# A change to a kernel

A Trainium2 kernel in Tile for eight cores. Each change is traced through the code before it is run; then its result is given, and at the end why.

## The inputs

From the reference program:

~~~python
D_MODEL = 1024
BATCH = 1
SEQ = 1024
DEPTH = 1
N_NSA_HEADS = 8
N_KV_HEADS = 2
GQA_GROUP = N_NSA_HEADS // N_KV_HEADS
HEAD_DIM = 64
NSA_WIDTH = N_NSA_HEADS * HEAD_DIM
KV_WIDTH = N_KV_HEADS * HEAD_DIM
N_BRANCHES = 3
N_GATES = N_BRANCHES * N_NSA_HEADS
CMP_BLOCK = 32
CMP_STRIDE = 16
CMP_HIDDEN = 4 * HEAD_DIM
SLC_BLOCK = 64
SLC_TOPK = 16
N_LOCAL_BLOCKS = 2
WINDOW = 512
Q_BLOCK = 128
GMLP_WIDTH = D_MODEL - NSA_WIDTH
N_GMLP_GROUPS = 8
GMLP_GROUP_DIM = GMLP_WIDTH // N_GMLP_GROUPS
GMLP_CHUNK = 128
IN_WIDTH = NSA_WIDTH + 6 * KV_WIDTH + N_GATES + 2 * GMLP_WIDTH
D_FF = ((8 * D_MODEL + 3 * 256 - 1) // (3 * 256)) * 256
N_BUCKETS = 32
REL_MAX_DISTANCE = 128
RMS_EPS = 1e-6
LN_EPS = 1e-5
kernel_name = "nsa_gmlp_parallel_hybrid"
gather_blocks = jax.vmap(jax.vmap(lambda blocks, ix: blocks[ix]))
_drawn_inputs = setup_float32
def setup_float32(seed: int = 0) -> dict:
    key = jax.random.key(0)
    ks = jax.random.split(key, 20)
    f32 = jnp.float32
    L = DEPTH
    def nrm(k, shape, scale):
        return jax.random.normal(k, shape, f32) * scale
    def gain(k, shape):
        return 1.0 + 0.05 * jax.random.normal(k, shape, f32)
    return {
        "x": nrm(ks[0], (BATCH, SEQ, D_MODEL), 1.0),
        "rel_bias": nrm(ks[1], (N_BUCKETS, N_NSA_HEADS), 0.5),
        "norm_mix_pre": gain(ks[2], (L, D_MODEL)),
        "norm_mix_post": gain(ks[3], (L, D_MODEL)),
        "norm_ffn_pre": gain(ks[4], (L, D_MODEL)),
        "norm_ffn_post": gain(ks[5], (L, D_MODEL)),
        "w_in": nrm(ks[6], (L, D_MODEL, IN_WIDTH), D_MODEL ** -0.5),
        "cmp_pos_k": nrm(ks[7], (L, CMP_BLOCK, HEAD_DIM), 0.1),
        "cmp_w1_k": nrm(ks[8], (L, CMP_BLOCK * HEAD_DIM, CMP_HIDDEN), (CMP_BLOCK * HEAD_DIM) ** -0.5),
        "cmp_w2_k": nrm(ks[9], (L, CMP_HIDDEN, HEAD_DIM), CMP_HIDDEN ** -0.5),
        "cmp_pos_v": nrm(ks[10], (L, CMP_BLOCK, HEAD_DIM), 0.1),
        "cmp_w1_v": nrm(ks[11], (L, CMP_BLOCK * HEAD_DIM, CMP_HIDDEN), (CMP_BLOCK * HEAD_DIM) ** -0.5),
        "cmp_w2_v": nrm(ks[12], (L, CMP_HIDDEN, HEAD_DIM), CMP_HIDDEN ** -0.5),
        "gmlp_ln_g": gain(ks[13], (L, GMLP_WIDTH)),
        "gmlp_ln_b": nrm(ks[14], (L, GMLP_WIDTH), 0.02),
        "gmlp_w_s": nrm(ks[15], (L, N_GMLP_GROUPS, GMLP_CHUNK, GMLP_CHUNK), GMLP_CHUNK ** -0.5),
        "gmlp_b_s": gain(ks[16], (L, N_GMLP_GROUPS, GMLP_CHUNK)),
        "w_out": nrm(ks[17], (L, D_MODEL, D_MODEL), D_MODEL ** -0.5),
        "w_gate_up": nrm(ks[18], (L, D_MODEL, 2 * D_FF), D_MODEL ** -0.5),
        "w_down": nrm(ks[19], (L, D_FF, D_MODEL), D_FF ** -0.5),
    }
def setup_float32(seed=0):
    import zlib
    import numpy as np
    out = dict(_drawn_inputs(seed))
    spreads = {}
    factors = {'cmp_pos_k': 8.0, 'gmlp_ln_b': 6.888}
    for name, (base, spread) in spreads.items():
        noise = np.random.default_rng([zlib.crc32(name.encode()), seed]).standard_normal(out[name].shape)
        drawn = base * np.exp(spread * noise) if base else spread * noise
        out[name] = jnp.asarray(drawn.astype(out[name].dtype))
    for name, factor in factors.items():
        out[name] = (out[name] * factor).astype(out[name].dtype)
    return out
def setup_inputs():
    return {k: jnp.asarray(v).astype(jnp.bfloat16) for k, v in setup_float32(0).items()}
~~~

## The kernel

This version passes the check below.

~~~python
import math
import numpy as np
import ml_dtypes
import concourse.bass as bass
from concourse import mybir
ACT = mybir.ActivationFunctionType
OP = mybir.AluOpType
AX = mybir.AxisListType
BF = mybir.dt.bfloat16
F32 = mybir.dt.float32
PSUM = bass.MemoryType.PSUM
DRAM = bass.MemoryType.DRAM
ALL = [list(range(8))]
NEG = -1e30
def input_shard_spec():
    return {
        "x": (None, ("core_a", "core_b", "hbm"), None),
        "rel_bias": (None, ("core_a", "core_b", "hbm")),
    }
def _bucket(d):
    n = np.maximum(d, 0)
    nf = np.maximum(n, 16).astype(np.float32)
    large = 16 + (np.log(nf / np.float32(16)) / np.float32(math.log(8.0)) * np.float32(16)).astype(np.int32)
    return np.where(n < 16, n, np.minimum(large, 31))
def _consts():
    eye = np.eye(128, dtype=np.float32)
    anti63 = np.zeros((128, 64), np.float32)
    for p in range(63):
        anti63[p, 62 - p] = 1
    oh = np.zeros((128, 128), np.float32)
    b = _bucket(np.arange(128))
    for n in range(128):
        oh[b[n], n] += 1
        oh[31, n] -= 1
    oh[32] = 1
    ohr = oh[:, ::-1]
    misc = np.concatenate([eye, eye[:, ::-1], anti63, oh, ohr], 1).astype(ml_dtypes.bfloat16)
    e8 = np.zeros((8, 512), np.float32)
    for g in range(8):
        e8[g, g * 64:(g + 1) * 64] = 1
    return misc, e8.astype(ml_dtypes.bfloat16)
def kernel(tc, ins, outs):
    nc = tc.nc
    out = outs[0]
    V, S, G, T, SY = nc.vector, nc.scalar, nc.gpsimd, nc.tensor, nc.sync
    x_d = ins["x"][0]
    w_in = ins["w_in"][0]
    c_misc, c_e8 = _consts()
    misc_d = nc.inline_tensor(c_misc, "c_misc")
    e8_d = nc.inline_tensor(c_e8, "c_e8")
    with tc.sbuf_pool(name="sb", bufs=1) as P, tc.psum_pool(name="ps", bufs=2) as Q, \
            tc.tile_pool(name="dr", bufs=1, space=DRAM) as D, tc.manual_schedule():
        def sb(name, shape, dt=BF, **kw):
            return P.tile(shape, dt, name=name, **kw)
        def psA(dt=F32):
            return Q.tile([128, 1024], F32, name="psA", tag="A", bufs=2)
        def psB(shape=(128, 512), dt=F32, tag="B"):
            return Q.tile(list(shape), dt, name="ps" + tag, tag=tag, bufs=2)
        def mm(o, l, r, start=True, stop=True):
            return T.matmul(o, l, r, start=start, stop=stop)
        def load(dst, src, after=None, eng=SY):
            d = eng.dma_start(dst, src)
            if after is not None:
                tc.add_manual_dep(d.ins, after.ins.name,
                                  mybir.DependencyInfo(mybir.DependencyClass.Sync, mybir.DependencyReason.DATA),
                                  reason="bulk load behind an exchange")
            return d
        xt = sb("xt", [128, 1024])
        load(xt[:], x_d)
        misc = sb("misc", [128, 576])
        load(misc[:], misc_d[:], eng=S)
        nc.scalar.preload_act_table(ACT.Exp)
        ident, anti, anti63 = misc[:, 0:128], misc[:, 128:256], misc[0:63, 256:319]
        oh, ohr = misc[0:33, 320:448], misc[0:33, 448:576]
        tab = sb("tab", [32, 1])
        gp = sb("gp", [16, 128])
        load(gp[0:8, :], ins["norm_mix_pre"][0].rearrange("(k p) -> k p", p=128))
        load(gp[8:16, :], ins["norm_ffn_pre"][0].rearrange("(k p) -> k p", p=128))
        load(tab[:], ins["rel_bias"][:, :], eng=S)
        wA = sb("wA", [128, 8, 1304], tag="wA")
        wB = sb("wB", [128, 8, 1024], tag="wB")
        w_in3 = w_in.rearrange("(k p) c -> p k c", p=128)
        load(wA[:, :, 768:1152], w_in3[:, :, 768:1152])
        load(wA[:, :, 0:512], w_in3[:, :, 0:512])
        load(wA[:, :, 512:768], w_in3[:, :, 512:768])
        load(wA[:, :, 1152:1304], w_in3[:, :, 1152:1304])
        warm = sb("warm", [128, 128])
        V.memset(warm[:], 0.0)
        mhalf = sb("mhalf", [128, 1], F32)
        G.memset(mhalf[:], -0.5)
        tl = sb("tl", [33, 20])
        G.memset(tl[:], 0.0)
        G.memset(tl[32:33, 0:8], NEG)
        G.memset(tl[32:33, 19:20], NEG)
        edge = sb("edge", [128, 128])
        G.memset(edge[:], 0.0)
        G.affine_select(out=edge[:], in_=edge[:], pattern=[[-1, 128]], compare_op=OP.is_gt, fill=NEG, base=0,
                        channel_multiplier=1)
        def spin(n, ps):
            for _ in range(n):
                mm(ps[:, 0:512].rearrange("p (a b) -> p a b", a=4), warm[:], warm[:].unsqueeze(1).to_broadcast([128, 4, 128]))
        wps = psB(tag="V")
        spin(7, wps)
        junk = sb("junk", [128, 1024], tag="junk")
        ss = sb("ss", [128, 2], F32)
        S.activation(junk[:, 0:512], xt[:, 0:512], ACT.Square, accum_out=ss[:, 0:1])
        V.scalar_tensor_tensor(junk[:, 512:1024], xt[:, 512:1024], 1.0, xt[:, 512:1024], OP.mult, OP.mult,
                               accum_out=ss[:, 1:2])
        rs = sb("rs", [128, 1], F32)
        def rstd(dst, s2, eps=1e-6):
            V.scalar_tensor_tensor(dst, s2[:, 0:1], 1024 * eps, s2[:, 1:2], OP.add, OP.add)
            G.tensor_tensor(dst, dst, mhalf[:], OP.pow)
        rstd(rs[:], ss)
        pg = psB((128, 16), BF)
        T.transpose(pg[:], gp[:], ident[0:16, 0:16])
        g8 = sb("g8", [128, 16], F32)
        V.tensor_scalar(g8[:], pg[:], 32.0, None, OP.mult)
        xs = sb("xs", [128, 1024], tag="xs")
        V.tensor_scalar(xs[:], xt[:], rs[:], None, OP.mult)
        spin(3, wps)
        v2 = sb("v2", [128, 8, 134], tag="v2")
        G.memset(v2[:, :, 64:65], 1.0)
        G.memset(v2[:, :, 129:134], 1.0)
        vc = sb("vc", [63, 65])
        G.memset(vc[:, 64:65], 1.0)
        xT = sb("xT", [128, 8, 128], tag="xT")
        def transp(dst, src, gains):
            for h in range(2):
                pt = psB((128, 4, 128), BF, tag="BV"[h])
                for k in range(4):
                    T.transpose(pt[:, k, :], src[:, (h * 4 + k) * 128:(h * 4 + k + 1) * 128], ident)
                if h == 0:
                    V.tensor_tensor(dst[:, 0:4], pt[:], gains[:, 0:4].unsqueeze(2).to_broadcast([128, 4, 128]), OP.mult)
                else:
                    for k in range(4):
                        S.mul(dst[:, 4 + k, :], pt[:, k, :], gains[:, 4 + k:5 + k])
        transp(xT, xs, g8[:, 0:8])
        V.tensor_copy(tl[0:32, 8:9], tab[:])
        V.tensor_copy(tl[0:32, 18:19], tab[:])
        pw = psB(tag="B")
        mm(pw[0:16, 0:128], tl[:, 0:16], oh)
        mm(pw[32:36, 0:128], tl[:, 16:20], ohr)
        wfs = sb("wfs", [36, 128])
        V.tensor_copy(wfs[0:16], pw[0:16, 0:128])
        V.tensor_copy(wfs[32:36], pw[32:36, 0:128])
        wf = D.tile([16, 128], BF, name="wf")
        wr = D.tile([4, 128], BF, name="wr")
        SY.dma_start(wr[:], wfs[32:36])
        SY.dma_start(wf[:], wfs[0:16])
        hk = sb("hk", [128, 2, 128])
        SY.dma_start(hk[:, 0, :], bass.AP(wr.tensor, 256, [[1, 128], [1, 128]]))
        SY.dma_start(hk[:, 1, :], bass.AP(wr.tensor, 128, [[1, 128], [1, 128]]))
        cb = sb("cb", [63, 1024])
        SY.dma_start(cb[:], bass.AP(wf.tensor, 1, [[16, 63], [1, 1024]]))
        posr = sb("posr", [32, 128])
        load(posr[:, 0:64], ins["cmp_pos_k"][0], eng=S)
        load(posr[:, 64:128], ins["cmp_pos_v"][0], eng=S)
        bs = sb("bs", [8, 128])
        load(bs[:], ins["gmlp_b_s"][0], eng=S)
        e8 = sb("e8", [8, 512])
        load(e8[:], e8_d[:], eng=S)
        tq = sb("tq", [128, 8, 128], tag="h1a")
        tk = sb("tk", [128, 8, 128], tag="h1b")
        t2 = sb("t2", [128, 2, 8, 128], tag="t2")
        recQ = sb("recQ", [128, 2, 8, 128])
        recK = sb("recK", [128, 8, 128])
        c2 = sb("c2", [128, 2, 1040])
        rv = sb("rv", [128, 8, 134])
        lo, hi = slice(0, 64), slice(64, 128)
        V.memset(recQ[hi, 0], 0.0)
        V.memset(recQ[lo, 1], 0.0)
        spin(2, wps)
        pk = psB((128, 2, 128), tag="V")
        for t, c in enumerate((768, 1024)):
            for k in range(8):
                mm(pk[:, t, :], wA[:, k, c:c + 128], xT[:, k, :], k == 0, k == 7)
        ck = sb("ck", [128, 2, 128])
        V.tensor_copy(ck[:], pk[:])
        for t, dst in enumerate((lo, hi)):
            for g, src in enumerate((lo, hi)):
                V.tensor_copy(tk[dst, g * 4:g * 4 + 4, :], ck[src, t, :].unsqueeze(1).to_broadcast([64, 4, 128]))
        tq4 = tq[:].rearrange("p (t e) f -> p t e f", e=2)
        for t in range(2):
            pq = psA()[:, 0:256].rearrange("p (h f) -> p h f", h=2)
            for h in range(2):
                for k in range(8):
                    c = (t * 2 + h) * 128
                    mm(pq[:, h, :], wA[:, k, c:c + 128], xT[:, k, :], k == 0, k == 7)
            for e, src in enumerate((lo, hi)):
                for dst in (lo, hi):
                    o = tq4[dst, t * 2:t * 2 + 2, e, :]
                    if t:
                        S.mul(o, pq[src], 0.125)
                    else:
                        V.tensor_scalar(o, pq[src], 0.125, None, OP.mult)
        with tc.collective(replica_groups=ALL, shared_outs=[recQ[:], recK[:], c2[:], rv[:]], sems=3) as cc:
            n0 = cc.remote_dma_broadcast_einops(recK[:], tk[:], remote_sem=cc.sems[0], rearrange="R p S f -> S p R f")
            for br, rows in enumerate((lo, hi)):
                n0 += cc.remote_dma_broadcast_einops(recQ[rows, br], tq[rows], remote_sem=cc.sems[0],
                                                     rearrange="R p S f -> S p R f")
            pc = psB((128, 2, 128))
            for t, c in enumerate((512, 640)):
                for k in range(8):
                    mm(pc[:, t, :], wA[:, k, c:c + 128], xT[:, k, :], k == 0, k == 7)
            cv = sb("cv", [128, 2, 128])
            V.tensor_copy(cv[:], pc[:])
            for dst in (lo, hi):
                for g, src in enumerate((lo, hi)):
                    V.tensor_copy(t2[dst, :, g * 4:g * 4 + 4, :], cv[src].unsqueeze(2).to_broadcast([64, 2, 4, 128]))
            pv = psB((128, 2, 256), tag="V")
            for k in range(8):
                mm(pv[:, 0, 0:128], xT[:, k, :], wA[:, k, 896:1024], k == 0, k == 7)
            for k in range(8):
                mm(pv[:, 0, 128:256], xT[:, k, :], wA[:, k, 1152:1280], k == 0, k == 7)
            for k in range(8):
                mm(pv[:, 1, 0:24], xT[:, k, :], wA[:, k, 1280:1304], k == 0, k == 7)
            gt = sb("gt", [128, 24], F32)
            S.activation(gt[:], pv[:, 1, 0:24], ACT.Tanh, scale=0.5)
            for b in range(2):
                dst = v2[:, :, b * 65:b * 65 + 64].rearrange("p (g r) d -> p g r d", g=2)
                src = pv[:, 0, b * 128:(b + 1) * 128].rearrange("p (g d) -> p g d", g=2)
                for g in range(2):
                    S.copy(dst[:, g], src[:, g, :].unsqueeze(1).to_broadcast([128, 4, 64]))
            V.tensor_scalar(v2[:, :, 130:133], gt[:].rearrange("p (h b) -> p h b", b=3), 0.5, 0.5, OP.mult, OP.add)
            n1 = 0
            for half, off in ((lo, 16), (hi, 0)):
                for kv in range(2):
                    n1 += cc.remote_dma_broadcast_einops(
                        c2[half, kv, off:off + 1024].rearrange("p (r f) -> p r f", r=8), t2[half, kv],
                        remote_sem=cc.sems[1], rearrange="R p S f -> S p R f")
            n2 = cc.remote_dma_broadcast_einops(rv[:], v2[:], remote_sem=cc.sems[2], rearrange="R p S f -> S p R f")
            trig_c = cc.last_trigger
            cc.wait_inc(cc.sems[0], n0, acquire=[recQ[:], recK[:]])
            cc.wait_inc(cc.sems[1], n1, acquire=[c2[:]])
            cc.wait_inc(cc.sems[2], n2, acquire=[rv[:]])
        load(wB[:, :, 512:1024], w_in3[:, :, 1816:2328], trig_c)
        load(wB[:, :, 0:512], w_in3[:, :, 1304:1816], trig_c)
        lng = sb("lng", [128, 2, 512], tag="lng")
        load(lng[:, 0, :], ins["gmlp_ln_g"][0:1, :].partition_broadcast(128), trig_c)
        load(lng[:, 1, :], ins["gmlp_ln_b"][0:1, :].partition_broadcast(128), trig_c)
        w1 = {}
        w2 = {}
        for n in "kv":
            w1[n] = sb("w1" + n, [128, 16, 256], tag="w1" + n)
            src = ins["cmp_w1_" + n][0].rearrange("(b p d) h -> b d p h", b=2, p=16)
            for b in range(2):
                load(w1[n][b * 64:(b + 1) * 64], src[b], trig_c)
            w2[n] = sb("w2" + n, [128, 2, 64])
            load(w2[n][:], ins["cmp_w2_" + n][0].rearrange("(t p) d -> p t d", p=128), trig_c)
        wsr = sb("wsr", [128, 8, 128], tag="wsr")
        load(wsr[:], ins["gmlp_w_s"][0].rearrange("g t s -> t g s"), trig_c)
        wo = sb("wo", [128, 8, 1024], tag="wo")
        load(wo[:], ins["w_out"][0].rearrange("(k p) c -> p k c", p=128), trig_c)
        gpost = sb("gpost", [128, 2, 1024])
        load(gpost[:, 0, :], ins["norm_mix_post"][0:1, :].partition_broadcast(128), trig_c)
        load(gpost[:, 1, :], ins["norm_ffn_post"][0:1, :].partition_broadcast(128), trig_c)
        wgu = ins["w_gate_up"][0].rearrange("(k p) c -> p k c", p=128)
        FW = [512] * 5 + [256]
        wg, wu = [], []
        def load_gu(c, after):
            w = FW[c]
            wt = sb(f"wgu{c}", [128, 2, 8, w], tag=("wgu0", "wgu1", "wgu2", "wgu3", "wB", "w1v")[c])
            load(wt[:, 0], wgu[:, :, c * 512:c * 512 + w], after)
            load(wt[:, 1], wgu[:, :, 2816 + c * 512:2816 + c * 512 + w], after)
            wg.append(wt[:, 0])
            wu.append(wt[:, 1])
        for c in range(3):
            load_gu(c, trig_c)
        pp = psB((64, 64), BF)
        T.transpose(pp[:, 0:32], posr[:, 0:64], ident[0:32, 0:32])
        T.transpose(pp[:, 32:64], posr[:, 64:128], ident[0:32, 0:32])
        pos = sb("pos", [64, 2, 32])
        V.tensor_copy(pos[:], pp[:].rearrange("p (k f) -> p k f", k=2))
        zu = sb("zu", [128, 512], tag="ob1")
        zv = sb("zv", [128, 512], tag="ob0")
        gx = {}
        def gproj_a(c):
            pu = psB(tag="V")
            for k in range(8):
                mm(pu[:], xT[:, k, :], wB[:, k, c - 1304:c - 792], k == 0, k == 7)
            xu = sb(f"xu{c}", [128, 512], tag=f"sg{c > 1304}")
            sq = sb(f"xq{c}", [128, 512], F32, tag="junk" if c == 1304 else "xs")
            S.copy(xu[:], pu[:])
            S.activation(sq[:], pu[:], ACT.Square)
            G.tensor_scalar(sq[:], sq[:], 0.044715, 1.0, OP.mult, OP.add)
            G.tensor_tensor(sq[:], sq[:], xu[:], OP.mult)
            gx[c] = xu, sq
        def gproj_b(c):
            S.activation(gx[c][1][:], gx[c][1][:], ACT.Tanh, scale=math.sqrt(2 / math.pi))
        def gproj_c(c):
            xu, sq = gx[c]
            if c == 1304:
                V.scalar_tensor_tensor(zu[:], sq[:], 1.0, xu[:], OP.add, OP.mult)
                return
            V.scalar_tensor_tensor(sq[:], sq[:], 1.0, xu[:], OP.add, OP.mult)
            bst = sb("bst", [128, 6], F32)
            mv = sb("mv", [128, 2], F32)
            lr = sb("lr", [128, 1], F32)
            V.bn_stats(bst[:], sq[:])
            V.bn_aggr(mv[:], bst[:])
            G.tensor_scalar(lr[:], mv[:, 1:2], 4e-5, None, OP.add)
            G.tensor_tensor(lr[:], lr[:], mhalf[:], OP.pow)
            gx["ln"] = mv, lr
        def gproj_d():
            mv, lr = gx["ln"]
            sq = gx[1816][1]
            zn = sb("zn", [128, 512], tag="zn")
            V.tensor_scalar(zn[:], sq[:], mv[:, 0:1], lr[:], OP.subtract, OP.mult)
            G.tensor_tensor(zn[:], zn[:], lng[:, 0, :], OP.mult)
            G.tensor_tensor(zv[:], zn[:], lng[:, 1, :], OP.add)
        wsT = sb("wsT", [128, 8, 128])
        mixed = sb("mixed", [128, 1024], tag="h1b")
        mT = sb("mT", [128, 8, 128])
        def spatial_a():
            G.affine_select(out=wsr[:], in_=wsr[:], pattern=[[0, 8], [-1, 128]], compare_op=OP.is_ge, fill=0.0, base=0,
                            channel_multiplier=1)
        def spatial_a2():
            pws = psB((128, 8, 128), BF)
            for g in range(8):
                T.transpose(pws[:, g, :], wsr[:, g, :], ident)
            S.copy(wsT[:], pws[:])
        def spatial_b():
            psv = psB(tag="V")
            for g in range(8):
                sl = slice(g * 64, (g + 1) * 64)
                mm(psv[:, sl], wsT[:, g, :], zv[:, sl], True, False)
                mm(psv[:, sl], bs[:], e8[:, sl], False, True)
            V.scalar_tensor_tensor(mixed[:, 512:1024], psv[:], 0.5, zu[:], OP.mult, OP.mult)
        def spatial_c():
            pm = psB((128, 4, 128), BF, tag="V")
            for k in range(4):
                T.transpose(pm[:, k, :], mixed[:, 512 + k * 128:512 + (k + 1) * 128], ident)
            S.copy(mT[:, 4:8, :], pm[:])
        negm = sb("negm", [128, 3, 8], F32)
        kc = sb("kc", [64, 64])
        osw = sb("osw", [128, 8, 64], F32, tag="h1a")
        oc = sb("oc", [128, 8, 64], F32, tag="wsr")
        oall = sb("oall", [128, 8, 64])
        units = [(br, i) for i in (7, 6, 1, 0, 5, 4, 3, 2) for br in range(2)]
        P_, PT_, A_ = {}, {}, {}
        def count(u):
            br, i = u
            return i + 1 if br == 0 else min(i, 4) + 1
        def logits(u):
            br, i = u
            cnt = count(u)
            A = psA()
            near = min(2, cnt)
            def qk(n, start, stop):
                mm(A[:, n * 128:(n + 1) * 128], recQ[:, br, i, :], recK[:, i - n, :], start, stop)
            for n in range(2, cnt):
                cut = br == 1 and n == 4
                qk(n, True, not cut)
            if br == 1 and cnt == 5:
                mm(A[:, 512:640], edge[:], ident, False, True)
            mm(A[:, 0:near * 128], anti, hk[:, 0:near, :].rearrange("p n f -> p (n f)"), True, False)
            for n in range(near):
                qk(n, False, n == near - 1)
            A_[u] = A
        def rowmax(u):
            br, i = u
            V.tensor_reduce(negm[:, br, i:i + 1], A_[u][:, 0:count(u) * 128], AX.X, OP.max, negate=True)
        def expo(u):
            br, i = u
            cnt = count(u)
            P_[u] = sb(f"P{br}", [128, (8, 5)[br], 128], tag=f"P{br}", bufs=2)
            S.activation(P_[u][:, 0:cnt, :], A_[u][:, 0:cnt * 128].rearrange("p (n f) -> p n f", f=128), ACT.Exp,
                         bias=negm[:, br, i:i + 1])
        def flip(u):
            br, i = u
            cnt = count(u)
            tp = psB((128, 8, 128), BF)
            for n in range(cnt):
                T.transpose(tp[:, n, :], P_[u][:, n, :], ident)
            PT_[u] = sb(f"PT{br}", [128, (8, 5)[br], 128], tag=f"PT{br}", bufs=2)
            (S.copy if br == 0 else V.tensor_copy)(PT_[u][:, 0:cnt, :], tp[:, 0:cnt, :])
        av = {}
        def avs(u):
            br, i = u
            if i % 2 and br == 0:
                av[0] = psB((128, 2, 2, 65), tag="V")
            a = av[0]
            cnt = count(u)
            for n in range(cnt):
                mm(a[:, i % 2, br, :], PT_[u][:, n, :], rv[:, i - n, br * 65:br * 65 + 65], n == 0, n == cnt - 1)
            if i % 2 == 0 and br == 1:
                den = sb("den", [128, 2, 2], F32, tag="den", bufs=2)
                V.tensor_scalar(den[:], a[:, :, :, 64], 1e-30, None, OP.max)
                V.reciprocal(den[:], den[:])
                V.tensor_tensor(den[:], den[:], rv[:, i:i + 2, 131:133], OP.mult)
                o = sb("ob", [128, 2, 2, 64], F32, tag="ob", bufs=2)
                V.tensor_tensor(o[:], a[:, :, :, 0:64], den[:].unsqueeze(3).to_broadcast([128, 2, 2, 64]), OP.mult)
                G.tensor_tensor(osw[:, i:i + 2, :], o[:, :, 0, :], o[:, :, 1, :], OP.add)
                if i == 2:
                    for j in (4, 2):
                        G.tensor_tensor(oall[:, j:j + 2, :], osw[:, j:j + 2, :], oc[:, j:j + 2, :], OP.add)
        cx = {}
        def comp_a():
            V.tensor_copy(c2[lo, :, 1024:1040], pos[:, :, 0:16])
            V.tensor_copy(c2[hi, :, 1024:1040], pos[:, :, 16:32])
        def comp_b(kv):
            if kv == 0:
                cx["hp"] = psB((128, 4, 64), tag="V")
            n = "kv"[kv]
            blk = c2[:, kv, 16:1040].rearrange("p (c f) -> p c f", f=16)
            for t in range(2):
                for p in range(16):
                    mm(cx["hp"][:, kv * 2 + t, :], w1[n][:, p, t * 128:(t + 1) * 128], blk[:, :, p], p == 0, p == 15)
        def comp_c():
            hp = cx["hp"]
            hb = sb("hb", [128, 4, 63], F32, tag="junk")
            bias = sb("hbias", [128, 4], F32)
            V.tensor_copy(bias[:], hp[:, :, 63])
            V.tensor_tensor(hb[:], hp[:, :, 0:63], bias[:].unsqueeze(2).to_broadcast([128, 4, 63]), OP.add)
            sq = sb("sq", [128, 4, 63], F32, tag="zn")
            G.tensor_tensor(sq[:], hb[:], hb[:], OP.mult)
            G.tensor_scalar(sq[:], sq[:], 0.044715, 1.0, OP.mult, OP.add)
            G.tensor_tensor(sq[:], sq[:], hb[:], OP.mult)
            cx["hb"], cx["sq"] = hb, sq
        def comp_d():
            hb, sq = cx["hb"], cx["sq"]
            S.activation(sq[:], sq[:], ACT.Tanh, scale=math.sqrt(2 / math.pi))
        def comp_e():
            hb, sq = cx["hb"], cx["sq"]
            hg = sb("hg", [128, 4, 63])
            V.scalar_tensor_tensor(hg[:], sq[:], 1.0, hb[:], OP.add, OP.mult)
            pc = psB((64, 2, 64), tag="V")
            for t in range(2):
                mm(pc[:, 0, 0:63], w2["k"][:, t, :], hg[:, t, :], t == 0, t == 1)
            for t in range(2):
                mm(pc[0:63, 1, :], hg[:, 2 + t, :], w2["v"][:, t, :], t == 0, t == 1)
            V.tensor_scalar(kc[:, 0:63], pc[:, 0, 0:63], 0.5, None, OP.mult)
            V.tensor_scalar(vc[:, 0:64], pc[0:63, 1, :], 0.5, None, OP.mult)
        def cb_a():
            Ac = psB((128, 8, 64), tag="V")
            for i in range(8):
                mm(Ac[:, i, 0:63], recQ[lo, 0, i, :], kc[:, 0:63], True, False)
                mm(Ac[:, i, 0:63], cb[:, i * 128:(i + 1) * 128], anti63, False, True)
            V.tensor_reduce(negm[:, 2, :], Ac[:, :, 0:63], AX.X, OP.max, negate=True)
            V.memset(negm[0:31, 2, 0:1], 0.0)
            lc = sb("lc", [128, 8, 63], F32, tag="junk")
            V.tensor_tensor(lc[:], Ac[:, :, 0:63], negm[:, 2, :].unsqueeze(2).to_broadcast([128, 8, 63]), OP.add)
            cx["Pc"] = sb("Pc", [128, 8, 63], tag="zn")
            S.activation(cx["Pc"][:], lc[:], ACT.Exp)
        def cb_b():
            tp = psB((128, 8, 128), BF)
            for i in range(8):
                T.transpose(tp[0:63, i, :], cx["Pc"][:, i, :], ident)
            cx["PTc"] = sb("PTc", [63, 8, 128], tag="xs")
            S.copy(cx["PTc"][:], tp[0:63])
        def cb_c():
            for g in range(2):
                a = psB((128, 4, 65), tag="V")
                for n in range(4):
                    mm(a[:, n, :], cx["PTc"][:, g * 4 + n, :], vc[:])
                den = sb("denc", [128, 4], F32, tag="denc", bufs=2)
                V.tensor_scalar(den[:], a[:, :, 64], 1e-30, None, OP.max)
                V.reciprocal(den[:], den[:])
                V.tensor_tensor(den[:], den[:], rv[:, g * 4:g * 4 + 4, 130], OP.mult)
                V.tensor_tensor(oc[:, g * 4:g * 4 + 4], a[:, :, 0:64], den[:].unsqueeze(2).to_broadcast([128, 4, 64]),
                                OP.mult)
        def cb_d():
            G.tensor_tensor(oall[:, 6:8, :], osw[:, 6:8, :], oc[:, 6:8, :], OP.add)
            G.tensor_tensor(oall[:, 0:2, :], osw[:, 0:2, :], oc[:, 0:2, :], OP.add)
        fill = {3: [lambda: gproj_a(1816)], 5: [lambda: gproj_b(1816), lambda: gproj_a(1304)],
                6: [lambda: gproj_c(1816)], 7: [lambda: gproj_b(1304), comp_a], 8: [lambda: gproj_c(1304), gproj_d],
                9: [lambda: comp_b(0)], 10: [lambda: comp_b(1), comp_c], 12: [comp_d, spatial_a], 13: [comp_e],
                14: [cb_a], 15: [cb_b, spatial_a2], 16: [cb_c, cb_d, spatial_b], 17: [spatial_c]}
        for n in range(len(units) + 3):
            if n < len(units):
                logits(units[n])
                rowmax(units[n])
            if 0 <= n - 2 < len(units):
                flip(units[n - 2])
            if n < len(units):
                expo(units[n])
            if 0 <= n - 3 < len(units):
                avs(units[n - 3])
            for f in fill.get(n, ()):
                f()
        mx3 = mixed[:, 0:512].rearrange("p (r d) -> p r d", r=8)
        with tc.collective(replica_groups=ALL, shared_outs=[mixed[:]], sems=1) as cc:
            (s0,) = cc.sems
            n0 = cc.remote_dma_broadcast_einops(mx3, oall[:], remote_sem=s0, rearrange="R p S f -> S p R f")
            trig_o = cc.last_trigger
            cc.wait_inc(s0, n0, acquire=[mixed[:, 0:512]])
        G.tensor_scalar(gpost[:], gpost[:], 32.0, None, OP.mult)
        for c in range(3, 6):
            load_gu(c, trig_o)
        po = [psA(), psA()]
        def oproj(ks, last):
            for n in range(2):
                for k in ks:
                    mm(po[n][:, 0:512], mT[:, k, :], wo[:, k, n * 512:(n + 1) * 512], k == 4, last and k == ks[-1])
        oproj((4, 5, 6, 7), False)
        wps = psB(tag="V")
        spin(4, wps)
        pm = psB((128, 4, 128), BF, tag="V")
        for k in range(4):
            T.transpose(pm[:, k, :], mixed[:, k * 128:(k + 1) * 128], ident)
        S.copy(mT[:, 0:4, :], pm[:])
        oproj((0, 1, 2, 3), True)
        junk = sb("junk2", [128, 1024], tag="junk")
        H = (slice(0, 512), slice(512, 1024))
        def sumsq(src, dst, h):
            S.activation(junk[:, H[h]], src, ACT.Square, accum_out=dst[:, h:h + 1])
        def postnorm(ps, gain, resid, dst, name, between):
            ssn = sb("ss" + name, [128, 2], F32)
            sumsq(ps[0][:, 0:512], ssn, 0)
            sumsq(ps[1][:, 0:512], ssn, 1)
            rn = sb("rs" + name, [128, 1], F32)
            rstd(rn[:], ssn)
            tmp = [sb(f"tmp{name}{h}", [128, 512], tag=("t2", "zn")[h]) for h in range(2)]
            S.mul(tmp[1][:], ps[1][:, 0:512], rn[:])
            V.scalar_tensor_tensor(tmp[0][:], ps[0][:, 0:512], rn[:], gain[:, H[0]], OP.mult, OP.mult)
            V.tensor_tensor(dst[0][:], tmp[0][:], resid[0], OP.add)
            between(0)
            V.tensor_tensor(tmp[1][:], tmp[1][:], gain[:, H[1]], OP.mult)
            V.tensor_tensor(dst[1][:], tmp[1][:], resid[1], OP.add)
            between(1)
        h1 = [sb("h1_0", [128, 512], tag="h1a"), sb("h1_1", [128, 512], tag="ob1")]
        ss3 = sb("ss3", [128, 2], F32)
        postnorm(po, gpost[:, 0, :], [xt[:, h] for h in H], h1, "2", lambda h: sumsq(h1[h][:], ss3, h))
        spin(8, wps2 := psB(tag="V"))
        rs3 = sb("rs3", [128, 1], F32)
        rstd(rs3[:], ss3)
        nc.scalar.preload_act_table(ACT.Silu)
        hs = sb("hs", [128, 1024], tag="xs")
        for h in range(2):
            V.tensor_scalar(hs[:, H[h]], h1[h][:], rs3[:], None, OP.mult)
        hT = sb("hT", [128, 8, 128], tag="xT")
        transp(hT, hs, g8[:, 8:16])
        spin(2, wps2)
        wdt = [sb("wd0", [128, 10, 1024], tag="wA"), sb("wd1", [128, 4, 1024], tag="w1k"),
               sb("wd2", [128, 8, 1024], tag="wo")]
        def wd(t):
            return wdt[0][:, t] if t < 10 else wdt[1][:, t - 10] if t < 14 else wdt[2][:, t - 14]
        for t0, t1_ in ((0, 4), (4, 10), (10, 14), (14, 18), (18, 22)):
            n = 0 if t0 < 10 else 1 if t0 < 14 else 2
            o = (0, 10, 14)[n]
            load(wdt[n][:, t0 - o:t1_ - o],
                 ins["w_down"][0, t0 * 128:t1_ * 128, :].rearrange("(t p) d -> p t d", p=128), trig_o)
        aTs = [sb(f"aT{n}", [128, 8, 128], tag=("P0", "P0", "PT0")[n], bufs=2) for n in range(3)]
        pd = [psA(), psA()]
        for c in range(6):
            nt = 4 if c < 5 else 2
            w = nt * 128
            pg_, pu_ = psB(), psB(tag="V")
            for ps_, ww in ((pg_, wg[c]), (pu_, wu[c])):
                for t in range(nt):
                    for k in range(8):
                        mm(ps_[:, t * 128:(t + 1) * 128], ww[:, k, t * 128:(t + 1) * 128], hT[:, k, :], k == 0, k == 7)
            sg = sb("sg", [128, 512], tag=f"sg{c % 2}")
            S.activation(sg[:, 0:w], pg_[:, 0:w], ACT.Silu)
            V.tensor_tensor(aTs[c // 2][:, c % 2 * 4:c % 2 * 4 + nt, :].rearrange("p t f -> p (t f)"), sg[:, 0:w], pu_[:, 0:w], OP.mult)
        for n in range(2):
            for t in range(22):
                mm(pd[n][:, 0:512], aTs[t // 8][:, t % 8, :], wd(t)[:, n * 512:(n + 1) * 512], t == 0, t == 21)
        yo = [sb("yo0", [128, 512], tag="ob0"), sb("yo1", [128, 512], tag="xs")]
        postnorm(pd, gpost[:, 1, :], [t[:] for t in h1], yo, "4", lambda h: None)
        ya = sb("ya", [128, 8, 1024], tag="wgu0")
        with tc.collective(replica_groups=ALL, shared_outs=[ya[:]], sems=2) as cc:
            n0 = [cc.remote_dma_broadcast_einops(ya[:, :, H[h]], yo[h][:], remote_sem=cc.sems[h], repeat="R p f -> S p R f")
                  for h in range(2)]
            for h in range(2):
                cc.wait_inc(cc.sems[h], n0[h], acquire=[ya[:, :, H[h]]])
        for h in range(2):
            SY.dma_start(out[0].rearrange("(r p) f -> p r f", p=128)[:, :, H[h]], ya[:, :, H[h]])
~~~

## The check

Each version is built for the chip and then run in the instruction-level simulator with its race detector on. The run must end, and the outputs must be finite and agree with the reference within bounds. A version can fail by a data race, a semaphore race, a deadlock, NaN or inf, wrong values, a read of memory that it has not written, or a refusal by the build. The simulator fills memory that was never written with NaN and refuses most reads of bytes that still belong to an earlier tile. Tile gives a tile its slot at its first write; tiles of one tag take their slots in the order in which the code first writes them, while other ready work may be reordered; a deadlock over slots is found when the kernel is built.

## Change 1, to the kernel above

~~~diff
--- before.py
+++ after.py
@@ -103,18 +103,18 @@
         spin(7, wps)
         junk = sb("junk", [128, 1024], tag="junk")
         ss = sb("ss", [128, 2], F32)
-        S.activation(junk[:, 0:512], xt[:, 0:512], ACT.Square, accum_out=ss[:, 0:1])
-        V.scalar_tensor_tensor(junk[:, 512:1024], xt[:, 512:1024], 1.0, xt[:, 512:1024], OP.mult, OP.mult,
+        S.activation(junk[:, 0:512], xt[:, 0:512], ACT.Square, scale=1 / 32, accum_out=ss[:, 0:1])
+        V.scalar_tensor_tensor(junk[:, 512:1024], xt[:, 512:1024], 1 / 1024, xt[:, 512:1024], OP.mult, OP.mult,
                                accum_out=ss[:, 1:2])
         rs = sb("rs", [128, 1], F32)
         def rstd(dst, s2, eps=1e-6):
-            V.scalar_tensor_tensor(dst, s2[:, 0:1], 1024 * eps, s2[:, 1:2], OP.add, OP.add)
+            V.scalar_tensor_tensor(dst, s2[:, 0:1], eps, s2[:, 1:2], OP.add, OP.add)
             G.tensor_tensor(dst, dst, mhalf[:], OP.pow)
         rstd(rs[:], ss)
         pg = psB((128, 16), BF)
         T.transpose(pg[:], gp[:], ident[0:16, 0:16])
         g8 = sb("g8", [128, 16], F32)
-        V.tensor_scalar(g8[:], pg[:], 32.0, None, OP.mult)
+        V.tensor_copy(g8[:], pg[:])
         xs = sb("xs", [128, 1024], tag="xs")
         V.tensor_scalar(xs[:], xt[:], rs[:], None, OP.mult)
         spin(3, wps)
@@ -233,11 +233,6 @@
             cc.wait_inc(cc.sems[0], n0, acquire=[recQ[:], recK[:]])
             cc.wait_inc(cc.sems[1], n1, acquire=[c2[:]])
             cc.wait_inc(cc.sems[2], n2, acquire=[rv[:]])
-        load(wB[:, :, 512:1024], w_in3[:, :, 1816:2328], trig_c)
-        load(wB[:, :, 0:512], w_in3[:, :, 1304:1816], trig_c)
-        lng = sb("lng", [128, 2, 512], tag="lng")
-        load(lng[:, 0, :], ins["gmlp_ln_g"][0:1, :].partition_broadcast(128), trig_c)
-        load(lng[:, 1, :], ins["gmlp_ln_b"][0:1, :].partition_broadcast(128), trig_c)
         w1 = {}
         w2 = {}
         for n in "kv":
@@ -247,6 +242,11 @@
                 load(w1[n][b * 64:(b + 1) * 64], src[b], trig_c)
             w2[n] = sb("w2" + n, [128, 2, 64])
             load(w2[n][:], ins["cmp_w2_" + n][0].rearrange("(t p) d -> p t d", p=128), trig_c)
+        load(wB[:, :, 512:1024], w_in3[:, :, 1816:2328], trig_c)
+        load(wB[:, :, 0:512], w_in3[:, :, 1304:1816], trig_c)
+        lng = sb("lng", [128, 2, 512], tag="lng")
+        load(lng[:, 0, :], ins["gmlp_ln_g"][0:1, :].partition_broadcast(128), trig_c)
+        load(lng[:, 1, :], ins["gmlp_ln_b"][0:1, :].partition_broadcast(128), trig_c)
         wsr = sb("wsr", [128, 8, 128], tag="wsr")
         load(wsr[:], ins["gmlp_w_s"][0].rearrange("g t s -> t g s"), trig_c)
         wo = sb("wo", [128, 8, 1024], tag="wo")
@@ -278,7 +278,7 @@
             pu = psB(tag="V")
             for k in range(8):
                 mm(pu[:], xT[:, k, :], wB[:, k, c - 1304:c - 792], k == 0, k == 7)
-            xu = sb(f"xu{c}", [128, 512], tag=f"sg{c > 1304}")
+            xu = sb(f"xu{c}", [128, 512], tag=f"sg{int(c > 1304)}")
             sq = sb(f"xq{c}", [128, 512], F32, tag="junk" if c == 1304 else "xs")
             S.copy(xu[:], pu[:])
             S.activation(sq[:], pu[:], ACT.Square)
@@ -321,10 +321,10 @@
             S.copy(wsT[:], pws[:])
         def spatial_b():
             psv = psB(tag="V")
+            mm(psv[:], bs[:], e8[:], True, False)
             for g in range(8):
                 sl = slice(g * 64, (g + 1) * 64)
-                mm(psv[:, sl], wsT[:, g, :], zv[:, sl], True, False)
-                mm(psv[:, sl], bs[:], e8[:, sl], False, True)
+                mm(psv[:, sl], wsT[:, g, :], zv[:, sl], False, g == 7)
             V.scalar_tensor_tensor(mixed[:, 512:1024], psv[:], 0.5, zu[:], OP.mult, OP.mult)
         def spatial_c():
             pm = psB((128, 4, 128), BF, tag="V")
@@ -334,7 +334,7 @@
         negm = sb("negm", [128, 3, 8], F32)
         kc = sb("kc", [64, 64])
         osw = sb("osw", [128, 8, 64], F32, tag="h1a")
-        oc = sb("oc", [128, 8, 64], F32, tag="wsr")
+        oc = sb("oc", [128, 8, 64], F32)
         oall = sb("oall", [128, 8, 64])
         units = [(br, i) for i in (7, 6, 1, 0, 5, 4, 3, 2) for br in range(2)]
         P_, PT_, A_ = {}, {}, {}
@@ -366,10 +366,15 @@
             P_[u] = sb(f"P{br}", [128, (8, 5)[br], 128], tag=f"P{br}", bufs=2)
             S.activation(P_[u][:, 0:cnt, :], A_[u][:, 0:cnt * 128].rearrange("p (n f) -> p n f", f=128), ACT.Exp,
                          bias=negm[:, br, i:i + 1])
+        tp_ = {}
+        def hum(u):
+            tp_[u] = psB((128, 8, 128), BF)
+            for n in range(4):
+                T.transpose(tp_[u][:, n, :], warm[:], ident)
         def flip(u):
             br, i = u
             cnt = count(u)
-            tp = psB((128, 8, 128), BF)
+            tp = tp_[u]
             for n in range(cnt):
                 T.transpose(tp[:, n, :], P_[u][:, n, :], ident)
             PT_[u] = sb(f"PT{br}", [128, (8, 5)[br], 128], tag=f"PT{br}", bufs=2)
@@ -446,7 +451,7 @@
             tp = psB((128, 8, 128), BF)
             for i in range(8):
                 T.transpose(tp[0:63, i, :], cx["Pc"][:, i, :], ident)
-            cx["PTc"] = sb("PTc", [63, 8, 128], tag="xs")
+            cx["PTc"] = sb("PTc", [63, 8, 128], tag="t2")
             S.copy(cx["PTc"][:], tp[0:63])
         def cb_c():
             for g in range(2):
@@ -462,11 +467,13 @@
         def cb_d():
             G.tensor_tensor(oall[:, 6:8, :], osw[:, 6:8, :], oc[:, 6:8, :], OP.add)
             G.tensor_tensor(oall[:, 0:2, :], osw[:, 0:2, :], oc[:, 0:2, :], OP.add)
-        fill = {3: [lambda: gproj_a(1816)], 5: [lambda: gproj_b(1816), lambda: gproj_a(1304)],
-                6: [lambda: gproj_c(1816)], 7: [lambda: gproj_b(1304), comp_a], 8: [lambda: gproj_c(1304), gproj_d],
-                9: [lambda: comp_b(0)], 10: [lambda: comp_b(1), comp_c], 12: [comp_d, spatial_a], 13: [comp_e],
-                14: [cb_a], 15: [cb_b, spatial_a2], 16: [cb_c, cb_d, spatial_b], 17: [spatial_c]}
+        fill = {5: [comp_a, lambda: comp_b(0)], 6: [lambda: comp_b(1), comp_c], 8: [comp_d], 9: [comp_e, spatial_a],
+                10: [cb_a, lambda: gproj_a(1816)], 11: [cb_b], 12: [cb_c, cb_d, lambda: gproj_b(1816)],
+                13: [lambda: gproj_c(1816), lambda: gproj_a(1304)], 14: [spatial_a2, gproj_d],
+                15: [lambda: gproj_b(1304), lambda: gproj_c(1304)], 17: [spatial_b], 18: [spatial_c]}
         for n in range(len(units) + 3):
+            if 0 <= n - 2 < len(units):
+                hum(units[n - 2])
             if n < len(units):
                 logits(units[n])
                 rowmax(units[n])
@@ -484,7 +491,6 @@
             n0 = cc.remote_dma_broadcast_einops(mx3, oall[:], remote_sem=s0, rearrange="R p S f -> S p R f")
             trig_o = cc.last_trigger
             cc.wait_inc(s0, n0, acquire=[mixed[:, 0:512]])
-        G.tensor_scalar(gpost[:], gpost[:], 32.0, None, OP.mult)
         for c in range(3, 6):
             load_gu(c, trig_o)
         po = [psA(), psA()]
@@ -503,7 +509,7 @@
         junk = sb("junk2", [128, 1024], tag="junk")
         H = (slice(0, 512), slice(512, 1024))
         def sumsq(src, dst, h):
-            S.activation(junk[:, H[h]], src, ACT.Square, accum_out=dst[:, h:h + 1])
+            S.activation(junk[:, H[h]], src, ACT.Square, scale=1 / 32, accum_out=dst[:, h:h + 1])
         def postnorm(ps, gain, resid, dst, name, between):
             ssn = sb("ss" + name, [128, 2], F32)
             sumsq(ps[0][:, 0:512], ssn, 0)
@@ -521,7 +527,13 @@
         h1 = [sb("h1_0", [128, 512], tag="h1a"), sb("h1_1", [128, 512], tag="ob1")]
         ss3 = sb("ss3", [128, 2], F32)
         postnorm(po, gpost[:, 0, :], [xt[:, h] for h in H], h1, "2", lambda h: sumsq(h1[h][:], ss3, h))
-        spin(8, wps2 := psB(tag="V"))
+        wps2 = psB(tag="B")
+        def spin_on(t, n):
+            for _ in range(n):
+                mm(wps2[:, 0:512], warm[:], t[:])
+        spin(6, wps2)
+        spin_on(h1[0], 3)
+        spin_on(h1[1], 4)
         rs3 = sb("rs3", [128, 1], F32)
         rstd(rs3[:], ss3)
         nc.scalar.preload_act_table(ACT.Silu)
~~~

### Trace

1. The diff by hunk, in order.
- First norm: `scale=1 / 32`, `1 / 1024`, plain `eps`; `g8` becomes a copy.
- The loads of `wB` and `lng` move behind those of `w1`, `w2`.
- `xu` tag becomes `sg0`/`sg1`.
- `spatial_b`: one full-width bias matmul opens bank `psv`.
- `oc` leaves tag `wsr`; `PTc` moves from `xs` to `t2`.
- `hum` allocates the flip's tag-B tile and writes four transposes of `warm` first.
- `fill` is rescheduled, now up to key 18.
- The `gpost` scaling by 32 goes; `sumsq` gets `scale=1 / 32`.
- `wps2` moves from V to B, and `spin_on` reads `h1`.

2. Do the scalings agree? ScalarE computes func(scale*in), so Square gives x²/1024; the VectorE half gives (x/1024)*x. `rstd` adds the halves and `eps`, then takes power -0.5, which gives 1/rms. Before, (sum+1024·eps)^-0.5 was 1/(32·rms), and the 32 was returned in `g8` and `gpost`. Both multipliers are removed. The users of `rstd` are `ss`, `ssn` (two norms) and `ss3`; the last three go through the changed `sumsq`. The layer norm's `lr` does not use `rstd`. Every norm is consistent.

3. `spatial_b`. `bs[:]` is [8,128] and `e8[:]` is [8,512], so the output is [128,512] fp32, exactly one bank. Start clears the bank's bits, writes every column and sets them. Trip g=0 adds to columns 0:64, g=3 to 192:256, g=7 to 448:512, all with start False. The Trainium skill says a matmul without `first_mm` adds where the bit is set, and that `last_mm` has no effect. No start falls within the group, so no partial sum is lost. The sum equals the old one.

4. Space. `f"sg{c > 1304}"` used to print `sgTrue` and `sgFalse`, two tags of 1024 B apart from `sg0` and `sg1`. Merging saves 2048 B, and separate `oc` costs 8*64*4 = 2048 B. `PTc` is 2048 B in a 4096 B slot. The main items are: wgu0-3 65536, wA 20864, wB 16384, wo 16384, w1k and w1v 16384, P/PT 13312, gpost 4096, recQ 4096, c2 4160, t2 4096. With all the others, padded to 32 B, the sum is about 212000 of about 212800 B. That is tight, but net growth is 2048 - 2048 = 0 B, which settles it.

5. Tag lifetimes under the new `fill`.
- `junk`: hb at n=6, last read in `comp_e` n=9; lc at 10, read by Exp at 10; xq1304 at 13, last read at 15; then junk2.
- `zn`: sq 6 to 9, Pc 10 to 11, zn at 14.
- `xs`: xq1816 written at 10, last read in `gproj_d` at 14. `PTc` would have collided here at n=11, but it now has `t2`.
- `wsr`: selected at 9, transposed at 14; `oc` is written at 12, hence its own slot.
- `sg1`: xu1816 10 to 13; `sg0`: xu1304 13 to 15. The FFN `sg` tiles come later.
Each next first write is placed after the last read of the one before.

6. Can `PTc` overwrite `t2` while remote sends still read it? The `sems[1]` wait counts arrivals, not this core's own sends. The slot release depends on all accessors of `t2`, and the broadcasts take `t2[half, kv]` as source, so they are accessors. `tq` to `osw` at n=6 relies on the same release and earlier still. The internals of the collective are not printed; no printed line lets `PTc` bypass the release.

7. Who writes the data first? `comp_a` at n=5 precedes `comp_b`, after the acquire of `c2`. `comp_e` at 9 writes `kc` and `vc`; `cb_a` at 10 and `cb_c` at 12 read them. `cb_d` at 12 reads osw 6:8 (unit 3, avs n=6) and 0:2 (unit 7, avs n=10). The final add at n=18 reads osw 4:6 (n=14) and 2:4 (n=18), and `oc` from n=12. `zv` (14), `wsT` (14) and `zu` (15) precede 17. Loop `range(19)` reaches n=18, so `spatial_c` does run.

8. Tag V, two slots. `av` is held over n=3-6, 7-10, 11-14, 15-18.
- n=5: `hp` takes the other slot, read out in `comp_c` at 6. n=7 uses the slot emptied at 6.
- n=9: `pc`, read at once. n=10: `avs` empties `av` before `Ac` and `pu` are written.
- n=11: the new `av` follows the evacuation of `Ac`. n=12: the two `a` tiles share the other slot, each read before the next is needed.
- n=13: `pu`. n=17: `psv` beside `av`; n=18: `pm` after the last `avs`.
No tile needs a slot whose release is issued later on a blocked engine, so no cycle forms.

9. Tag B with `hum`. First trip n=2: tile 0 gets four warm transposes, then flip overwrites 0:8 and the copy reads 0:8. At n=3 the other slot is used. At n=11 `cb_b` adds a tile after flip's copy; n=12 `hum` reuses the slot of unit 9, copied at 11. Last n=17: unit 15. For i=0 the count is 1, and the surplus blocks are never read. A bf16 transpose overwrites, so nothing accumulates; the operands are all bf16. PE writes only after the copy of the previous occupant, by tile tracking.

10. `wps2` in B: `transp` takes the other B slot for h=0; `spin(2, wps2)` is the last use, before the first `pg_` in the FFN loop. `h1` tiles are [128,512] bf16, written in `postnorm` before `spin_on`; the output is 512 fp32, one bank. No deadlock arises.

11. Moved loads keep their `trig_c` dependency. `wB` is first read at n=10 and its load is earlier in the code; `load_gu(4)` takes that slot only after the loop. The reorder closes on tile dependencies.

12. Weighing: no fault is found. The riskiest access is `PTc` over `t2`, closed by the release on all accessors of `t2`; next is V occupancy at n=10, closed by `avs` preceding the fills. The forecast is that the version should pass.

Verdict before the run: it passes the check (chance of passing: 85 in 100).

### Result

The version passed the check.

## Why change 1 passed

A near version deadlocked:

~~~text
concourse.bass_interp.DeadlockException: Deadlock detected!
Tile PTc_808 (needed by I-809, InstTensorCopy from kernel.py::455) is waiting for a slot of tag 'xs' of pool 'sb' (bufs=1); all of that tag's slots are held by xq1816_764.
If the tiles on a line above must be live at the same time, raise bufs= for their tag or give some of them another tag.
Core 0, ins I-828, InstTensorCopy from kernel.py::381 deadlocked waiting for instruction I-809, InstTensorCopy from kernel.py::455 to start in instruction I-828
Core 0, ins I-830, InstActivation from kernel.py::367 deadlocked waiting for instruction I-828, InstTensorCopy from kernel.py::381 to start in instruction I-830
[cut]
~~~

From that version to this one:

~~~diff
--- before.py
+++ after.py
@@ -279,5 +279,5 @@
             for k in range(8):
                 mm(pu[:], xT[:, k, :], wB[:, k, c - 1304:c - 792], k == 0, k == 7)
-            xu = sb(f"xu{c}", [128, 512], tag=f"sg{c > 1304}")
+            xu = sb(f"xu{c}", [128, 512], tag=f"sg{int(c > 1304)}")
             sq = sb(f"xq{c}", [128, 512], F32, tag="junk" if c == 1304 else "xs")
             S.copy(xu[:], pu[:])
@@ -335,5 +335,5 @@
         kc = sb("kc", [64, 64])
         osw = sb("osw", [128, 8, 64], F32, tag="h1a")
-        oc = sb("oc", [128, 8, 64], F32, tag="wsr")
+        oc = sb("oc", [128, 8, 64], F32)
         oall = sb("oall", [128, 8, 64])
         units = [(br, i) for i in (7, 6, 1, 0, 5, 4, 3, 2) for br in range(2)]
@@ -452,5 +452,5 @@
             for i in range(8):
                 T.transpose(tp[0:63, i, :], cx["Pc"][:, i, :], ident)
-            cx["PTc"] = sb("PTc", [63, 8, 128], tag="xs")
+            cx["PTc"] = sb("PTc", [63, 8, 128], tag="t2")
             S.copy(cx["PTc"][:], tp[0:63])
         def cb_c():
~~~

The likeliest break was slot lifetime under the new `fill`. `gproj_a(1816)` now first writes `xq1816`, tag `xs`, at n=10; its Tanh comes at n=12 and its last reader, `gproj_d`, at n=14. `cb_b` writes `PTc` between them, at n=11. With `bufs=1`, a tile's first write waits until the slot's holder is released. `tag="t2"` avoids this: the old `t2` sources were sent before the loop.

The near version kept `tag="xs"`. Its message says `PTc_808`, needed by I-809, waits for a slot held by `xq1816_764`. I-828 waits for I-809 to start, and I-830 waits for I-828. I-809 is at line 455, which by the last hunk's line numbers is `S.copy(cx["PTc"][:], tp[0:63])`; the Tanh of n=12, which reads and writes `xq1816`, stands behind it on ScalarE, so the release could never come.

`oc` had the same fault: first write at n=12 in `cb_c`, while `wsr` is read by `spatial_a2` at n=14; its own slot closes that (not run alone). `int(c > 1304)` pays for those 2048 B.

The rule comes from the message and the printed tag rules. The starting kernel was protected by order: `gproj_d` at n=8 before `cb_b` at 15, and `spatial_a2` at 15 before `cb_c` at 16.

On a chip. No chip run of this version is shown, and a pass in the simulator leaves that open.

The trace in hindsight. The forecast was right. Step 5 decided it: "`PTc` would have collided here at n=11" is exactly what the near version's message reports, and its `wsr` line explains why `oc` left that tag. Step 4's total holds when every tile is padded to 32 B: 212000 of about 212800 B, about 800 B spare; keeping four `sg` tags beside a separate `oc` would give 214048 B. Step 6 rested on collective internals that are not printed; the pass settles in the simulator that `t2` is released in time. The tag V and B counts of steps 8 and 9 stand on recount, though step 9 leaves out the B tile that `spatial_a2` takes at n=14; it finds its slot free after the flip's copy of n=13.

To carry over. When work is rescheduled in a loop over `bufs=1` tags, list for each shared tag the first write and last read of every tile by trip, and check that no new tile is first written before the holder's last reader on an in-order engine.
